# Prefetch order of raw operand tiles in the cell pipeline `run_cells`

A Trainium2 kernel in Tile, reviewed for correctness before it was run.

## The reference

~~~python
import jax, jax.numpy as jnp
from jax import lax
import numpy as np
D_MODEL = 1024
BATCH = 1
SEQ = 1024
DEPTH = 1
GLA_HEADS = 4
GLA_DK = 128
GLA_DV = 256
GLA_KW = GLA_HEADS * GLA_DK
GLA_VW = GLA_HEADS * GLA_DV
GATE_RANK = 16
GATE_NORMALIZER = 16.0
GLA_CHUNK = 64
CONV_WIDTH = 1024
CONV_GROUPS = 8
CONV_K = 3
PLE_DIM = 256
EPS = 1e-6
SPLITS = [GLA_KW, GLA_KW, GLA_VW, GLA_VW, GATE_RANK,
          CONV_WIDTH, CONV_WIDTH, CONV_WIDTH, CONV_WIDTH,
          D_MODEL, D_MODEL]
IN_COLS = sum(SPLITS)
kernel_name = "hybrid_gla_shortconv_gated_merge"
def rms_norm(x, g):
    xf = x.astype(jnp.float32)
    y = xf * lax.rsqrt(jnp.mean(xf * xf, axis=-1, keepdims=True) + EPS)
    return (y * g.astype(jnp.float32)).astype(x.dtype)
def gla_chunked(q, k, v, gk):
    bsz, s, h, dk = q.shape
    dv = v.shape[-1]
    n = s // GLA_CHUNK
    def to_chunks(t):
        return t.astype(jnp.float32).reshape(bsz, n, GLA_CHUNK, h, t.shape[-1]).transpose(1, 0, 3, 2, 4)
    q, k, v, gk = to_chunks(q) * (dk ** -0.5), to_chunks(k), to_chunks(v), to_chunks(gk)
    b = jnp.cumsum(gk, axis=3)
    b_last = b[:, :, :, -1:, :]
    q_in = q * jnp.exp(b)
    k_in = k * jnp.exp(-b)
    k_dec = k * jnp.exp(b_last - b)
    causal = jnp.tril(jnp.ones((GLA_CHUNK, GLA_CHUNK), dtype=bool))
    a = jnp.where(causal, jnp.einsum('nbhid,nbhjd->nbhij', q_in, k_in), 0.0)
    o_intra = jnp.einsum('nbhij,nbhjv->nbhiv', a, v)
    decay = jnp.exp(b_last[:, :, :, 0, :])
    def step(state, xs):
        q_n, k_n, v_n, d_n = xs
        o_n = jnp.einsum('bhcd,bhdv->bhcv', q_n, state)
        state = d_n[..., None] * state + jnp.einsum('bhcd,bhcv->bhdv', k_n, v_n)
        return state, o_n
    state0 = jnp.zeros((bsz, h, dk, dv), jnp.float32)
    _, o_inter = lax.scan(step, state0, (q_in, k_dec, v, decay))
    o = o_intra + o_inter
    return o.transpose(1, 0, 3, 2, 4).reshape(bsz, s, h, dv)
def causal_dwconv(u, w):
    s = u.shape[1]
    u_pad = jnp.pad(u, ((0, 0), (CONV_K - 1, 0), (0, 0)))
    y = w[0] * u_pad[:, 0:s, :]
    for j in range(1, CONV_K):
        y = y + w[j] * u_pad[:, j:j + s, :]
    return y
def setup_inputs(seed: int = 0) -> dict:
    key = jax.random.key(seed)
    ks = jax.random.split(key, 20)
    nrm = lambda k, shape, scale: jax.random.normal(k, shape, jnp.float32) * scale
    gain = lambda k, shape: 1.0 + 0.05 * jax.random.normal(k, shape, jnp.float32)
    return {
        "x": nrm(ks[0], (BATCH, SEQ, D_MODEL), 1.0),
        "p": nrm(ks[1], (DEPTH, BATCH, SEQ, PLE_DIM), 1.0),
        "norm_mix_g": gain(ks[2], (DEPTH, D_MODEL)),
        "w_in": nrm(ks[3], (DEPTH, D_MODEL, IN_COLS), D_MODEL ** -0.5),
        "b_merge": nrm(ks[4], (DEPTH, 2 * D_MODEL), 0.02),
        "w_gk2": nrm(ks[5], (DEPTH, GATE_RANK, GLA_KW), GATE_RANK ** -0.5),
        "b_gk": nrm(ks[6], (DEPTH, GLA_KW), 0.02),
        "gla_norm_g": gain(ks[7], (DEPTH, GLA_DV)),
        "conv_w": nrm(ks[8], (DEPTH, CONV_K, CONV_WIDTH), CONV_K ** -0.5),
        "w_branch_a": nrm(ks[9], (DEPTH, GLA_VW, D_MODEL), GLA_VW ** -0.5),
        "w_branch_c": nrm(ks[10], (DEPTH, CONV_WIDTH, D_MODEL), CONV_WIDTH ** -0.5),
        "w_out": nrm(ks[11], (DEPTH, D_MODEL, D_MODEL), D_MODEL ** -0.5),
        "norm_ple_g": gain(ks[12], (DEPTH, D_MODEL)),
        "w_ple_gate": nrm(ks[13], (DEPTH, D_MODEL, D_MODEL), D_MODEL ** -0.5),
        "w_ple_proj": nrm(ks[14], (DEPTH, PLE_DIM, D_MODEL), PLE_DIM ** -0.5),
        "norm_final_g": gain(ks[15], (D_MODEL,)),
    }
def reference(x, p, norm_mix_g, w_in, b_merge, w_gk2, b_gk, gla_norm_g, conv_w,
              w_branch_a, w_branch_c, w_out, norm_ple_g, w_ple_gate, w_ple_proj,
              norm_final_g):
    bsz, s, _ = x.shape
    idx = np.cumsum(SPLITS)[:-1].tolist()
    for i in range(DEPTH):
        h = rms_norm(x, norm_mix_g[i])
        proj = jnp.einsum('bsd,dc->bsc', h, w_in[i])
        (q, k, v, z_a, gk_low, cb, cc, xc, z_c, g_a, g_c) = jnp.split(proj, idx, axis=-1)
        gk = jax.nn.log_sigmoid((jnp.einsum('bsr,rk->bsk', gk_low, w_gk2[i]) + b_gk[i]).astype(jnp.float32)) / GATE_NORMALIZER
        o = gla_chunked(q.reshape(bsz, s, GLA_HEADS, GLA_DK),
                        k.reshape(bsz, s, GLA_HEADS, GLA_DK),
                        v.reshape(bsz, s, GLA_HEADS, GLA_DV),
                        gk.reshape(bsz, s, GLA_HEADS, GLA_DK))
        o = rms_norm(o, gla_norm_g[i]).reshape(bsz, s, GLA_VW).astype(x.dtype)
        y_a = jnp.einsum('bsv,vd->bsd', o * jax.nn.silu(z_a), w_branch_a[i])
        u = causal_dwconv(cc * xc, conv_w[i])
        y_c = jnp.einsum('bsc,cd->bsd', (cb * u) * jax.nn.silu(z_c), w_branch_c[i])
        b_ga, b_gc = b_merge[i][:D_MODEL], b_merge[i][D_MODEL:]
        merged = jax.nn.sigmoid(g_a + b_ga) * y_a + jax.nn.sigmoid(g_c + b_gc) * y_c
        x = x + jnp.einsum('bsd,de->bse', merged, w_out[i])
        ple_gate = jax.nn.sigmoid(jnp.einsum('bsd,de->bse', rms_norm(x, norm_ple_g[i]), w_ple_gate[i]))
        x = x + ple_gate * jnp.einsum('bsq,qd->bsd', p[i], w_ple_proj[i])
    return rms_norm(x, norm_final_g)
_drawn_inputs = setup_inputs
def setup_inputs(seed=0):
    import zlib
    import numpy as np
    out = dict(_drawn_inputs(seed))
    spreads = {}
    factors = {'b_merge': 8.0, 'b_gk': 8.0, 'gla_norm_g': 4.133, 'norm_ple_g': 21.285}
    for name, (base, spread) in spreads.items():
        noise = np.random.default_rng([zlib.crc32(name.encode()), seed]).standard_normal(out[name].shape)
        drawn = base * np.exp(spread * noise) if base else spread * noise
        out[name] = __import__('jax').numpy.asarray(drawn.astype(out[name].dtype))
    for name, factor in factors.items():
        out[name] = (out[name] * factor).astype(out[name].dtype)
    return out
~~~

## The kernel before

This version deadlocked:

~~~text
DeadlockException: Deadlock detected!
Tile v1raw0_847 (needed by I-848, InstDMACopy from kernel.py::214) is waiting for a slot of tag 'raw' of pool 'bp' (bufs=4); all of that tag's slots are held by v0raw0_803, v0raw1_805, v2raw0_798, v2raw1_800.
If the tiles on a line above must be live at the same time, raise bufs= for their tag or give some of them another tag.
  line 864, in kernel: with _tile.TileContext(nc, schedule_with_timeline_sim=True) as tc:
~~~

~~~python
from contextlib import ExitStack
import concourse.bass as bass
import concourse.tile as tile
from concourse import mybir
from concourse.masks import make_identity
from concourse._compat import with_exitstack
F32 = mybir.dt.float32
F32R = mybir.dt.float32r
BF16 = mybir.dt.bfloat16
I32 = mybir.dt.int32
AF = mybir.ActivationFunctionType
ALU = mybir.AluOpType
P = 128
D = 1024
SEQ = 1024
HALF = 512
H = 4
DV = 256
CH = 64
NP = HALF // P
EPS = 1e-6
RING = 8
@with_exitstack
def kernel_body(
    ctx: ExitStack,
    tc: tile.TileContext,
    x: bass.AP,
    wc: bass.AP,
    wb: bass.AP,
    wgl: bass.AP,
    wgk2: bass.AP,
    wpe: bass.AP,
    pT: bass.AP,
    vecs: bass.AP,
    gmb: bass.AP,
    gbc: bass.AP,
    tri: bass.AP,
    out: bass.AP,
):
    nc = tc.nc
    PS = bass.MemoryType.PSUM
    tt = nc.vector.tensor_tensor
    stt = nc.vector.scalar_tensor_tensor
    act = nc.scalar.activation
    def f(ap):
        return ap.bitcast(F32)
    def phase(name):
        return tc.tile_pool(name=name, bufs=1, reuse_waits="tile")
    cp = ctx.enter_context(tc.tile_pool(name="cp", bufs=1))
    rp = ctx.enter_context(tc.tile_pool(name="rp", bufs=1))
    bp = ctx.enter_context(tc.tile_pool(name="bp", bufs=1))
    sm = ctx.enter_context(tc.tile_pool(name="sm", bufs=4))
    psm = ctx.enter_context(tc.tile_pool(name="psm", bufs=1, space=PS))
    psx = ctx.enter_context(tc.tile_pool(name="psx", bufs=1, space=PS))
    pso = ctx.enter_context(tc.tile_pool(name="pso", bufs=2, space=PS))
    dr = ctx.enter_context(tc.tile_pool(name="dr", bufs=1, space=bass.MemoryType.DRAM))
    ident = cp.tile([P, P], F32, name="ident")
    make_identity(nc, ident)
    mhalf = cp.tile([P, 1], F32, name="mhalf")
    nc.gpsimd.memset(mhalf, -0.5)
    trim = cp.tile([P, P], I32, name="trim")
    vec = cp.tile([P, 62], F32, name="vec")
    dcs = cp.tile([P, H, 2, NP, 2], F32, name="dcs")
    dds = cp.tile([P, H, 2, NP], F32, name="dds")
    junk = cp.tile([P, D], BF16, name="junk")
    bgk = vec[:, 0:4]
    bga = vec[:, 4:12]
    bgc = vec[:, 12:20]
    gple = vec[:, 44:52]
    ggla = vec[:, 60:62]
    cw = vec[:, 20:44].rearrange("p (j k) -> p j k", k=8)
    def dram(name, *shape):
        return dr.tile([P, *shape], F32, name=name)
    ped = [dram(f"ped{b}", D) for b in range(8)]
    s1d = [dram(f"s1d{c}", 512) for c in range(4)]
    cd = [[dram(f"cd{h}_{i}", HALF) for i in range(2)] for h in range(H)]
    qkd = [[dram(f"qkd{h}_{i}", NP, 5 * P) for i in range(2)] for h in range(H)]
    vd = [[dram(f"vd{h}_{i}", NP, 2, DV) for i in range(2)] for h in range(H)]
    szd = [[dram(f"szd{h}_{i}", NP, 2, P) for i in range(2)] for h in range(H)]
    od = [[dram(f"od{i}_{kh}", 4, HALF) for kh in range(2)] for i in range(2)]
    ud = [[dram(f"ud{i}_{kh}", 4, HALF) for kh in range(2)] for i in range(2)]
    gad = [[dram(f"gad{k}_{i}", HALF) for i in range(2)] for k in range(8)]
    gcd = [[dram(f"gcd{k}_{i}", HALF) for i in range(2)] for k in range(8)]
    mcd = [[dram(f"mcd{k}_{i}", HALF) for i in range(2)] for k in range(8)]
    md = [dram(f"md{i}", 2, 2, 2, 4, P) for i in range(2)]
    x2d = [dram(f"x2d{b}", D) for b in range(8)]
    gd = [[dram(f"gd{p}_{q}", 2, 4, P) for q in range(2)] for p in range(4)]
    load = nc.sync.dma_start
    store = nc.sync.dma_start
    def split(hi, lo, src):
        nc.scalar.copy(hi, src)
        tt(lo, src, f(hi), op=ALU.subtract)
    pinned = [False]
    def pin(ins):
        if pinned[0]:
            tc.keep_in_program_order(ins)
    def mm(*a, **kw):
        pin(nc.tensor.matmul(*a, skip_group_check=True, **kw))
    def transpose(o, i):
        pin(nc.tensor.transpose(o, i, ident))
    def mm3(acc, ahi, alo, bhi, blo, start, stop):
        mm(acc, ahi, bhi, start=start, stop=False)
        mm(acc, ahi, blo, start=False, stop=False)
        mm(acc, alo, bhi, start=False, stop=stop)
    woven = []
    def weave(gen, after=1):
        woven.append([after, gen])
    def tick():
        for e in list(woven):
            e[0] -= 1
            while e[0] <= 0:
                n = next(e[1], None)
                if n is None:
                    woven.remove(e)
                    break
                e[0] = n
    def finish_woven():
        while woven:
            tick()
    turn = [0]
    def bank(name):
        i = turn[0] % 5
        turn[0] += 1
        return psm.tile([P, 512], F32, tag=f"m{i}", name=name)
    def slot(k, s, name, shape=(4, 512), dtype=F32R):
        return rp.tile([P, *shape], dtype, tag=f"r{k}{s}", name=name)
    def resident(name, k, src):
        hi, lo = slot(k, "h", f"{name}{k}hi"), slot(k, "l", f"{name}{k}lo")
        for c in range(2):
            cs = slice(2 * c, 2 * c + 2)
            split(hi[:, cs, :], lo[:, cs, :], src[:, cs, :])
        return hi, lo
    def combine(dst, a, b, op):
        for c in range(2):
            cs = slice(2 * c, 2 * c + 2)
            tt(dst[:, cs, :], a[:, cs, :], b[:, cs, :], op=op)
    def build(name, side, q, again=None):
        res = [None] * 7
        def put(k, src):
            res[k] = resident(name, k, src)
        if side == "A":
            def s1():
                combine(q[0], q[0], q[1], ALU.subtract)
                combine(q[1], q[1], q[2], ALU.add)
                put(1, q[1])
            def s2():
                combine(q[1], q[2], q[0], ALU.subtract)
                put(2, q[1])
            def s5():
                combine(q[3], q[3], q[1], ALU.subtract)
                put(5, q[3])
            steps = [lambda: put(0, q[0]), s1, s2, lambda: put(3, q[3]), lambda: put(4, q[0]), s5,
                     lambda: put(6, q[2])]
        else:
            t = {}
            def t0():
                t["a"] = q(0)
                t["b"] = q(1)
                put(0, t["a"])
            def t1():
                t["c"] = q(2)
                combine(t["a"], t["b"], t["a"], ALU.subtract)
                put(1, t["a"])
            def t2():
                t["d"] = q(3)
                combine(t["a"], t["c"], t["a"], ALU.subtract)
                put(2, t["a"])
            def t3():
                put(3, t["d"])
                combine(t["d"], t["d"], t["a"], ALU.subtract)
                t["b"] = q(1)
            def t4():
                combine(t["b"], t["c"], t["b"], ALU.subtract)
                put(4, t["b"])
            steps = [t0, t1, t2, t3, t4, lambda: put(5, t["c"]), lambda: put(6, t["d"])]
        return res, steps
    def ring_steps(name, side, raw):
        keep = {}
        def put(src):
            hi = bp.tile([P, 4, P], F32R, tag="whi", name=f"{name}hi", bufs=RING)
            lo = bp.tile([P, 4, P], F32R, tag="wlo", name=f"{name}lo", bufs=RING)
            split(hi, lo, src)
            return hi, lo
        def two(key, a, b, op=ALU.subtract):
            t = bp.tile([P, 4, P], F32, tag="T", name=f"{name}{key}", bufs=3)
            tt(t, a(), b(), op=op)
            keep[key] = t
            return put(t)
        r = lambda n, i: lambda: raw()[n][:, i]
        k = lambda key: lambda: keep[key]
        if side == "A":
            a11, a21, a12, a22 = r(0, 0), r(0, 1), r(1, 0), r(1, 1)
            return [lambda: put(a11()), lambda: two("S1", a21, a22, ALU.add), lambda: two("S2", k("S1"), a11),
                    lambda: put(a12()), lambda: two("S3", a11, a21), lambda: two("S4", a12, k("S2")),
                    lambda: put(a22())]
        b11, b12, b22, b21 = r(0, 0), r(0, 1), r(1, 0), r(1, 1)
        return [lambda: put(b11()), lambda: two("T1", b12, b11), lambda: two("T2", b22, k("T1")),
                lambda: put(b21()), lambda: two("T3", b22, b12), lambda: put(b22()),
                lambda: two("T4", b21, k("T2"))]
    cells = []
    class Cell:
        def __init__(self, name, side, src, res, cons, prods=range(7), begin=None, after=None, s5=None, c22=None,
                     s1=None):
            self.name, self.side, self.src, self.res, self.cons = name, side, src, res, cons
            self.prods, self.begin, self.after = list(prods), begin, after
            self.s5, self.c22, self.s1 = s5, c22, s1
            self.raw, self.ring = None, {}
            cells.append(self)
        def load(self):
            if self.raw is None:
                self.raw = []
                for n in range(2):
                    t = bp.tile([P, 2, 4, P], F32, tag="raw", name=f"{self.name}raw{n}", bufs=4)
                    load(t, self.src[n])
                    self.raw.append(t)
                self.steps = ring_steps(self.name, self.side, lambda: self.raw)
        def prep(self, k):
            if k not in self.ring:
                self.load()
                self.ring[k] = self.steps[k]()
        def product(self, k, acc, start):
            self.prep(k)
            shi, slo = self.ring[k]
            rhi, rlo = self.res[k]
            for kt in range(4):
                mm3(acc, shi[:, kt, :], slo[:, kt, :], rhi[:, kt, :], rlo[:, kt, :], start and kt == 0, kt == 3)
                if kt % 2 == 1:
                    tick()
        def run(self, nxt):
            todo = [k for k in (nxt.prods if nxt else [])]
            n = len(self.prods)
            if self.begin:
                self.begin()
            X = V = Y = s5 = u2 = None
            for at, k in enumerate(self.prods):
                if k == 0:
                    X = bank(f"{self.name}X")
                    self.product(0, X, True)
                    Y = bank(f"{self.name}Y")
                    nc.scalar.copy(Y, X)
                elif k == 1:
                    if Y is None:
                        Y = bank(f"{self.name}Y")
                        nc.scalar.copy(Y, self.s1())
                    V = bank(f"{self.name}V")
                    self.product(1, V, True)
                    if self.s5:
                        s5 = self.s5(V)
                    else:
                        s5 = bp.tile([P, 512], F32, tag="s5", name=f"{self.name}s5")
                        nc.scalar.copy(s5, V)
                elif k == 2:
                    self.product(2, Y, False)
                    u2 = bp.tile([P, 512], F32, tag="u2", name=f"{self.name}u2")
                    nc.scalar.copy(u2, Y)
                    tt(V, V, u2, op=ALU.add)
                elif k == 3:
                    self.product(3, X, False)
                    self.cons(0, 0, X)
                elif k == 4:
                    self.product(4, Y, False)
                    c22 = self.c22() if self.c22 else bp.tile([P, 512], F32, tag="c22", name=f"{self.name}c22")
                    tt(c22, Y, s5, op=ALU.add)
                    self.cons(1, 1, c22)
                elif k == 5:
                    self.product(5, V, False)
                    self.cons(0, 1, V)
                elif k == 6:
                    self.product(6, Y, False)
                    self.cons(1, 0, Y)
                upto = len(todo) * (at + 1) // n
                for kk in todo[len(todo) * at // n:upto]:
                    nxt.prep(kk)
                if self.after:
                    self.after(at)
    def run_cells(cs, more=()):
        cs, more = list(cs), list(more)
        seq = cs + more
        for n, c in enumerate(cs):
            if n + 2 < len(seq):
                seq[n + 2].load()
            c.run(seq[n + 1] if n + 1 < len(seq) else None)
    evs = ExitStack()
    ep = evs.enter_context(phase("ev"))
    def ev(name):
        return ep.tile([P, 512], F32, tag="ev", name=name, bufs=3)
    def rstd_of(ms, name, ms2=None, tag="rstd"):
        r = sm.tile([P, 1], F32, tag=tag, name=name)
        if ms2 is None:
            nc.gpsimd.tensor_scalar(r, ms, EPS, None, op0=ALU.add)
        else:
            nc.gpsimd.tensor_scalar(r, ms, ms2, EPS, op0=ALU.add, op1=ALU.add)
        nc.gpsimd.tensor_tensor(r, r, mhalf, op=ALU.pow)
        return r
    def rows(b):
        return slice(b * P, (b + 1) * P)
    def gate_cons(c, bias, dst):
        def cons(i, j, src):
            k = 2 * c + j
            t = ev(f"g{k}_{i}")
            act(t, src, AF.Sigmoid, bias=bias[:, k:k + 1])
            store(dst[k][i], t)
        return cons
    def merge_c(c):
        def cons(i, j, src):
            k = 2 * c + j
            g, t = ev(f"gc{k}_{i}"), ev(f"mc{k}_{i}")
            load(g, gcd[k][i])
            tt(t, src, g, op=ALU.mult)
            store(mcd[k][i], t)
        return cons
    def merge_a(c, pool):
        def cons(i, j, src):
            k = 2 * c + j
            g = pool.tile([P, 512], F32, tag="ga", name=f"ga{k}_{i}", bufs=2)
            m = pool.tile([P, 512], F32, tag="mc", name=f"mcl{k}_{i}", bufs=2)
            load(g, gad[k][i])
            load(m, mcd[k][i])
            tt(g, src, g, op=ALU.mult)
            tt(g, g, m, op=ALU.add)
            store(md[i][:, :, k // 4, :, k % 4, :], g.rearrange("p (a b t) -> p a b t", a=2, b=2))
        return cons
    W = {}
    for n, name in enumerate([f"v{h}" for h in range(4)] + ["q0", "k0", "q1", "k1"] + [f"za{h}" for h in range(4)]
                             + [f"{m}{g}" for g in range(4) for m in ("cc", "xc", "zc", "cb")]
                             + [f"ga{c}" for c in range(4)] + [f"gc{c}" for c in range(4)]
                             + [f"yc{c}" for c in range(4)] + [f"ya{c}" for c in range(4)]):
        W[name] = [wc[n, 0], wc[n, 1]]
    hres = [None] * 7
    zero = bp.tile([P, 512], F32R, tag="c22", name="zero")
    nc.vector.memset(f(zero), 0.0)
    warm = [bank(f"warm{i}") for i in range(5)]
    for _ in range(2):
        for w in warm:
            mm(w, zero[:, 0:P], zero, start=True, stop=True)
    with phase("prep0") as pool:
        pr_ = slot(1, "h", "pTraw", (2, SEQ), F32)
        wr_ = slot(1, "l", "wperaw", (2, D), F32)
        load(pr_, pT)
        load(wr_, wpe)
        xs = [slot(5 + n // 2, "hl"[n % 2], f"x0_{n}", (2, D), F32) for n in range(4)]
        xt = [xs[st // 2][:, st % 2, :] for st in range(8)]
        load(vec, vecs)
        gB = pool.tile([P, D], F32, name="gB")
        load(gB, gmb)
        for st in range(4):
            load(xt[st], x[rows(st), :])
        pre = [Cell(f"ga{c}p", "B", W[f"ga{c}"], hres, gate_cons(c, bga, gad), prods=(0, 3)) for c in range(4)]
        pre[0].load()
        pre[1].load()
        for st in range(4, 8):
            load(xt[st], x[rows(st), :])
        load(trim, tri)
        pth, ptl = slot(2, "h", "pThi", (2, SEQ)), slot(2, "l", "pTlo", (2, SEQ))
        wph, wpl = slot(4, "h", "wpehi", (2, D)), slot(4, "l", "wpelo", (2, D))
        for hh in range(2):
            cs = slice(hh * 512, (hh + 1) * 512)
            split(wph[:, :, cs], wpl[:, :, cs], wr_[:, :, cs])
            split(pth[:, :, cs], ptl[:, :, cs], pr_[:, :, cs])
        q = [pool.tile([P, 4, HALF], F32, name=f"hq{i}") for i in range(4)]
        quad = {(0, 0): q[0], (1, 0): q[1], (1, 1): q[2], (0, 1): q[3]}
        def prep_x(st):
            ms = sm.tile([P, 1], F32, tag="ms", name=f"ms_x{st}")
            act(junk, xt[st], AF.Square, scale=1.0 / 32.0, accum_out=ms)
            r = rstd_of(ms, f"r_x{st}")
            stt(xt[st], xt[st], r[:, 0:1], gB, op0=ALU.mult, op1=ALU.mult)
            for kh in range(2):
                pt = pso.tile([P, 4, P], F32, tag="o", name=f"pt_x{st}_{kh}")
                for k in range(4):
                    kk = 4 * kh + k
                    transpose(pt[:, k, :], xt[st][:, kk * P:(kk + 1) * P])
                nc.scalar.copy(quad[st // 4, kh][:, :, (st % 4) * P:(st % 4 + 1) * P], pt)
        def pe_block(b):
            for c in range(2):
                acc = bank(f"pe{b}_{c}")
                for kt in range(2):
                    mm3(acc, pth[:, kt, rows(b)], ptl[:, kt, rows(b)], wph[:, kt, c * 512:(c + 1) * 512],
                        wpl[:, kt, c * 512:(c + 1) * 512], kt == 0, kt == 1)
                t = ev(f"pe{b}_{c}")
                nc.scalar.copy(t, acc)
                store(ped[b][:, c * 512:(c + 1) * 512], t)
        hb, steps = build("h", "A", q)
        def step(k):
            steps[k]()
            hres[k] = hb[k]
        for st in range(4):
            pe_block(st)
            prep_x(st)
        step(0)
        step(3)
        for st in range(4, 8):
            pe_block(st)
            prep_x(st)
        def first_two(c0, c1):
            xb = {}
            for c in (c0, c1):
                xb[c] = bank(f"{c.name}X")
                c.product(0, xb[c], True)
                t = ev(f"{c.name}s1")
                nc.scalar.copy(t, xb[c])
                store(s1d[pre.index(c)], t)
            for c in (c0, c1):
                c.product(3, xb[c], False)
                c.cons(0, 0, xb[c])
        first_two(pre[0], pre[1])
        for k in (1, 2):
            step(k)
        first_two(pre[2], pre[3])
        for k in (4, 6, 5):
            step(k)
    pinned[0] = True
    nc.vector.tensor_scalar(ggla, ggla, float(P) ** -0.5, None, op0=ALU.mult)
    with phase("v") as qp:
        def v_cons(h):
            def cons(i, j, src):
                if j == 1 and i == 1:
                    t = src
                else:
                    t = ev(f"vt{h}_{i}_{j}")
                    nc.scalar.copy(t, src)
                def flip():
                    pt = pso.tile([P, 4, P], F32, tag="o", name=f"pt_v{h}_{i}_{j}")
                    for s in range(4):
                        transpose(pt[:, s, :], t[:, s * P:(s + 1) * P])
                    hi = qp.tile([P, 4, P], F32R, tag="vhi", name=f"vhi{h}_{i}_{j}")
                    lo = qp.tile([P, 4, P], F32R, tag="vlo", name=f"vlo{h}_{i}_{j}")
                    split(hi, lo, pt)
                    js = slice(j * P, (j + 1) * P)
                    store(vd[h][i][:, :, 0, js], f(hi))
                    store(vd[h][i][:, :, 1, js], f(lo))
                    return
                    yield
                weave(flip(), 2)
            return cons
        def decays():
            smask = qp.tile([P, HALF], F32, name="smask")
            nc.gpsimd.memset(smask, 1.0)
            nc.gpsimd.memset(smask.rearrange("p (c t) -> p c t", t=CH)[:, :, 0:1], 0.0)
            graw = qp.tile([P, 8, 16], F32, name="graw")
            load(graw, wgl)
            gdif = qp.tile([P, 4, 16], F32, name="gdif")
            tt(gdif, graw[:, 4:8, :], graw[:, 0:4, :], op=ALU.subtract)
            glw = qp.tile([P, 12, 2, 32], F32R, name="glw")
            for i in range(2):
                split(glw[:, 0:8, i, 0:16], glw[:, 0:8, i, 16:32], graw)
                split(glw[:, 8:12, i, 0:16], glw[:, 8:12, i, 16:32], gdif)
            g2raw = qp.tile([64, 512], F32, name="g2raw")
            load(g2raw, wgk2)
            g2hi = qp.tile([64, 512], F32R, name="g2hi")
            g2lo = qp.tile([64, 512], F32R, name="g2lo")
            split(g2hi, g2lo, g2raw)
            yield 2
            for half in range(2):
                ops = ((0, 0), (4, 3)) if half == 0 else ((0, 1), (8, 6))
                lowp = psx.tile([P, 512], F32, tag="x", name=f"lowp{half}")
                n = 0
                for g0, k in ops:
                    for kt in range(4):
                        gl = glw[:, g0 + kt, :, :].rearrange("p a b -> p (a b)")
                        for s in range(2):
                            mm(lowp[:64], gl, hres[k][s][:, kt, :], start=n == 0, stop=n == 15)
                            n += 1
                low = qp.tile([64, 512], F32R, tag="low", name=f"low{half}")
                nc.scalar.copy(low, lowp[:64])
                tt(low[32:64], lowp[32:64], f(low[32:64]), op=ALU.subtract)
                yield 2
                t1 = qp.tile([P, H, HALF], F32, tag="t1", name=f"t1_{half}")
                c = qp.tile([P, H, HALF], F32, tag="c4", name=f"c4_{half}")
                for h in range(H):
                    zp = pso.tile([P, 512], F32, tag="o", name=f"zp{half}_{h}")
                    cs = slice(h * P, (h + 1) * P)
                    mm(zp, g2hi[:, cs], low, start=True, stop=False)
                    mm(zp, g2lo[:32, cs], low[:32], start=False, stop=True)
                    act(t1[:, h, :], zp, AF.Abs, bias=bgk[:, h:h + 1])
                    nc.vector.tensor_scalar(c[:, h, :], zp, bgk[:, h:h + 1], 0.0, op0=ALU.add, op1=ALU.min)
                    yield 2
                act(t1, t1, AF.Exp, scale=-1.0)
                act(t1, t1, AF.Ln, bias=1.0)
                for h in range(H):
                    tt(t1[:, h, :], t1[:, h, :], c[:, h, :], op=ALU.subtract)
                    nc.vector.tensor_tensor_scan(c[:, h, :], smask, t1[:, h, :], 0.0, op0=ALU.mult, op1=ALU.add)
                    store(cd[h][half], c[:, h, :])
                yield 6
        vs = [Cell(f"v{h}", "B", W[f"v{h}"], hres, v_cons(h)) for h in range(4)]
        vs[0].begin = lambda: weave(decays(), 1)
        qks = []
        for hp in range(2):
            qks.append(Cell(f"q{hp}", "B", W[f"q{hp}"], hres, None))
            qks.append(Cell(f"k{hp}", "B", W[f"k{hp}"], hres, None))
        run_cells(vs, qks[:2])
        finish_woven()
    with phase("qk") as qp:
        ex = lambda o, i_, sg: act(o, i_, AF.Exp, scale=sg / 16.0)
        def get_c(h, i, what):
            c = qp.tile([P, HALF], F32, tag="c", name=f"c{what}{h}_{i}", bufs=2)
            load(c, cd[h][i])
            return c.rearrange("p (n c t) -> p n c t", c=2, t=CH)
        def q_cons(hp):
            def cons(i, j, src):
                h = 2 * hp + j
                nm = f"{h}_{i}"
                c4 = get_c(h, i, "q")
                Q = qp.tile([P, NP, 4, CH], F32, tag="Q", name=f"Q{nm}")
                d = qp.tile([P, NP, CH], F32, tag="kd", name=f"kd{nm}")
                dc = dcs[:, h, i]
                tt(d, c4[:, :, 0, :], c4[:, :, 0, CH - 1:CH].to_broadcast([P, NP, CH]), op=ALU.subtract)
                ex(Q[:, :, 0:4:3, :], c4, -1.0)
                ex(Q[:, :, 2, :], d, -1.0)
                ex(dc, c4[:, :, :, CH - 1], -1.0)
                tt(dds[:, h, i], dc[:, :, 0], dc[:, :, 1], op=ALU.mult)
                q4 = src.rearrange("p (n c t) -> p n c t", c=2, t=CH)
                tt(Q[:, :, 0:4:2, :], q4[:, :, 0:1, :].to_broadcast([P, NP, 2, CH]), Q[:, :, 0:4:2, :], op=ALU.mult)
                tt(Q[:, :, 3, :], q4[:, :, 1, :], Q[:, :, 3, :], op=ALU.mult)
                tt(Q[:, :, 1, :], Q[:, :, 3, :], dc[:, :, 0:1].to_broadcast([P, NP, CH]), op=ALU.mult)
                hi = qp.tile([P, NP, P], F32R, tag="qdh", name=f"qdh{nm}")
                lo = qp.tile([P, NP, P], F32R, tag="qdl", name=f"qdl{nm}")
                Qf = Q.rearrange("p n s t -> p n (s t)")
                split(hi, lo, Qf[:, :, 0:P])
                store(qkd[h][i][:, :, 0:P], f(hi))
                store(qkd[h][i][:, :, P:2 * P], f(lo))
                store(qkd[h][i][:, :, 2 * P:3 * P], Qf[:, :, P:2 * P])
            return cons
        def k_cons(hp):
            def cons(i, j, src):
                h = 2 * hp + j
                nm = f"{h}_{i}"
                c4 = get_c(h, i, "k")
                kk = qp.tile([P, NP, 4, CH], F32, tag="kk", name=f"kk{nm}")
                dc = dcs[:, h, i]
                tt(kk[:, :, 0:4:3, :], c4, c4[:, :, :, CH - 1:CH].to_broadcast([P, NP, 2, CH]), op=ALU.subtract)
                ex(kk[:, :, 0:4:3, :], kk[:, :, 0:4:3, :], 1.0)
                ex(kk[:, :, 1, :], c4[:, :, 1, :], 1.0)
                k4 = src.rearrange("p (n c t) -> p n c t", c=2, t=CH)
                tt(kk[:, :, 0, :], k4[:, :, 0, :], kk[:, :, 0, :], op=ALU.mult)
                tt(kk[:, :, 1:4:2, :], k4[:, :, 1:2, :].to_broadcast([P, NP, 2, CH]), kk[:, :, 1:4:2, :],
                   op=ALU.mult)
                tt(kk[:, :, 2, :], kk[:, :, 0, :], dc[:, :, 1:2].to_broadcast([P, NP, CH]), op=ALU.mult)
                store(qkd[h][i][:, :, 3 * P:5 * P], kk.rearrange("p n s t -> p n (s t)"))
            return cons
        for hp in range(2):
            qks[2 * hp].cons, qks[2 * hp + 1].cons = q_cons(hp), k_cons(hp)
        def za_cons(h):
            def cons(i, j, src):
                t = ev(f"sz{h}_{i}_{j}")
                act(t, src, AF.Sigmoid)
                stt(t, src, ggla[:, j:j + 1], t, op0=ALU.mult, op1=ALU.mult)
                store(szd[h][i][:, :, j, :], t.rearrange("p (n t) -> p n t", t=P))
            return cons
        zas = [Cell(f"za{h}", "B", W[f"za{h}"], hres, za_cons(h)) for h in range(4)]
        run_cells(qks, zas[:2])
    with phase("conv") as vp:
        convs = []
        for g in range(4):
            t, u = [], []
            def cc_begin(g=g, t=t, u=u):
                for j in range(2):
                    t.append(vp.tile([P, SEQ + 2], F32, tag=f"t{j}", name=f"t{g}_{j}"))
                    u.append(vp.tile([P, SEQ], F32, tag=f"u{j}", name=f"u{g}_{j}"))
                    nc.gpsimd.memset(t[j][:, 0:2], 0.0)
            def cc_cons(i, j, src, t=t):
                nc.scalar.copy(t[j][:, 2 + i * HALF:2 + (i + 1) * HALF], src)
            done = {0: 0, 1: 0}
            def xc_cons(i, j, src, g=g, t=t, u=u, done=done):
                ts = t[j][:, 2 + i * HALF:2 + (i + 1) * HALF]
                tt(ts, src, ts, op=ALU.mult)
                done[j] += 1
                if done[j] == 2:
                    k = 2 * g + j
                    nc.vector.tensor_scalar(u[j], t[j][:, 0:SEQ], cw[:, 0, k:k + 1], None, op0=ALU.mult)
                    stt(u[j], t[j][:, 1:SEQ + 1], cw[:, 1, k:k + 1], u[j], op0=ALU.mult, op1=ALU.add)
                    stt(u[j], t[j][:, 2:SEQ + 2], cw[:, 2, k:k + 1], u[j], op0=ALU.mult, op1=ALU.add)
            def zc_cons(i, j, src, g=g, u=u):
                s = ev(f"s{g}_{i}_{j}")
                us = u[j][:, i * HALF:(i + 1) * HALF]
                act(s, src, AF.Sigmoid)
                tt(s, src, s, op=ALU.mult)
                tt(us, us, s, op=ALU.mult)
            def cb_cons(i, j, src, g=g, u=u):
                k = 2 * g + j
                us = u[j][:, i * HALF:(i + 1) * HALF]
                tt(us, src, us, op=ALU.mult)
                store(ud[i][k // 4][:, k % 4, :], us)
            for m, cons in (("cc", cc_cons), ("xc", xc_cons), ("zc", zc_cons), ("cb", cb_cons)):
                convs.append(Cell(f"{m}{g}", "B", W[f"{m}{g}"], hres, cons, begin=cc_begin if m == "cc" else None))
        def s1_of(c):
            def get():
                t = ev(f"s1l{c}")
                load(t, s1d[c])
                return t
            return get
        gas = [Cell(f"ga{c}", "B", W[f"ga{c}"], hres, gate_cons(c, bga, gad), prods=(1, 2, 4, 5, 6), s1=s1_of(c))
               for c in range(4)]
        run_cells(zas + convs, gas[:2])
    def attend(hp, ap, every):
        its = [(pr, 2 * hp + i) for pr in range(2 * NP) for i in range(2)]
        n, LAG = len(its), 3
        ins, ogs, scores, S, Sp = {}, {}, {}, {}, {}
        for i in range(2):
            h = 2 * hp + i
            S[h] = ap.tile([P, DV], F32, tag=f"S{i}", name=f"S{h}")
            Sp[h] = (ap.tile([P, DV], F32R, tag=f"Sh{i}", name=f"Sh{h}"),
                     ap.tile([P, DV], F32R, tag=f"Sl{i}", name=f"Sl{h}"))
        def fetch(it):
            pr, h = its[it]
            nm = f"{h}_{pr}"
            qk = ap.tile([P, 5 * P], F32R, tag="qkl", name=f"qkl{nm}", bufs=3)
            v = ap.tile([P, 2, DV], F32R, tag="vl", name=f"vl{nm}", bufs=3)
            sz = ap.tile([P, 2, P], F32, tag="szl", name=f"szl{nm}", bufs=5)
            load(f(qk), qkd[h][pr // NP][:, pr % NP])
            load(f(v), vd[h][pr // NP][:, pr % NP])
            load(sz, szd[h][pr // NP][:, pr % NP])
            ins[it] = qk, v, sz
        def step_a(it, X):
            pr, h = its[it]
            qk = f(ins[it][0])
            mm(X[:, 0:P], qk[:, 3 * P:4 * P], qk[:, 2 * P:3 * P], start=True, stop=True)
            if pr < 2 * NP - 1:
                transpose(X[:, P:2 * P], qk[:, 4 * P:5 * P])
        def read_a(it, X):
            pr, h = its[it]
            nm = f"{h}_{pr}"
            a = aTf[it % 2]
            nc.vector.copy_predicated(a, trim, X[:, 0:P])
            ke = None
            if pr < 2 * NP - 1:
                ke = (ap.tile([P, P], F32R, tag="keh", name=f"keh{nm}", bufs=2),
                      ap.tile([P, P], F32R, tag="kel", name=f"kel{nm}", bufs=2))
                split(*ke, X[:, P:2 * P])
            aT = (ap.tile([P, P], F32R, tag="aTh", name=f"aTh{nm}", bufs=2),
                  ap.tile([P, P], F32R, tag="aTl", name=f"aTl{nm}", bufs=2))
            split(*aT, a)
            scores[it] = aT, ke
        def step_b(it):
            pr, h = its[it]
            nm = f"{h}_{pr}"
            aT, ke = scores.pop(it)
            qk, v, _ = ins[it]
            vv = (v[:, 0, :], v[:, 1, :])
            op = pso.tile([P, 512], F32, tag="o", name=f"op{nm}")
            if pr > 0:
                mm3(op[:, 0:DV], qk[:, 0:P], qk[:, P:2 * P], *Sp[h], True, False)
            mm3(op[:, 0:DV], *aT, *vv, pr == 0, True)
            if ke is not None:
                mm3(op[:, DV:], *ke, *vv, True, True)
            ms = sm.tile([P, 1], F32, tag="ms", name=f"oms{nm}")
            act(junk[:, 0:DV], op[:, 0:DV], AF.Square, scale=float(P) ** -0.5 / 16.0, accum_out=ms)
            r = rstd_of(ms, f"or{nm}")
            if ke is not None:
                if pr == 0:
                    nc.vector.tensor_copy(S[h], op[:, DV:])
                else:
                    stt(S[h], S[h], dds[:, h, pr // NP, pr % NP:pr % NP + 1], op[:, DV:], op0=ALU.mult, op1=ALU.add)
                split(*Sp[h], S[h])
            og = ap.tile([P, DV], F32, tag="og", name=f"og{nm}", bufs=3)
            act(og, op[:, 0:DV], AF.Copy, scale=r[:, 0:1])
            ogs[it] = og
        def step_c(it, X):
            og = ogs.pop(it)
            for j in range(2):
                transpose(X[:, (2 + j) * P:(3 + j) * P], og[:, j * P:(j + 1) * P])
        def read_c(it, X):
            pr, h = its[it]
            o = ap.tile([P, 2, P], F32, tag="oT", name=f"oT{h}_{pr}", bufs=2)
            tt(o, X[:, 256:512].rearrange("p (j t) -> p j t", j=2), ins.pop(it)[2], op=ALU.mult)
            k = 2 * h % 4
            store(od[pr // NP][h // 2][:, k:k + 2, pr % NP * P:(pr % NP + 1) * P], o)
        fetch(0)
        fetch(1)
        yield 2
        for s in range(n + LAG):
            if s + 2 < n:
                fetch(s + 2)
            if s < n or s >= LAG:
                X = psx.tile([P, 512], F32, tag="x", name=f"X{hp}_{s}")
                if s >= LAG:
                    step_c(s - LAG, X)
                if s < n:
                    step_a(s, X)
                    read_a(s, X)
                if s >= LAG:
                    read_c(s - LAG, X)
            if 1 <= s <= n:
                step_b(s - 1)
            yield every
    def both(ap):
        yield from attend(0, ap, 2)
        yield from attend(1, ap, 2)
    gcs = [Cell(f"gc{c}", "B", W[f"gc{c}"], hres, gate_cons(c, bgc, gcd)) for c in range(4)]
    ures, ores = [None] * 7, [None] * 7
    ycs = [Cell(f"yc{c}", "B", W[f"yc{c}"], ures, merge_c(c)) for c in range(4)]
    with phase("att") as ap:
        aTf = [ap.tile([P, P], F32, name=f"aT{i}") for i in range(2)]
        for a in aTf:
            nc.gpsimd.memset(a, 0.0)
        gas[0].begin = lambda: weave(both(ap), 1)
        run_cells(gas + gcs[:3], [gcs[3], ycs[0]])
        finish_woven()
    def quads(pool, name, src):
        q = []
        for n, s in enumerate(src):
            t = pool.tile([P, 4, 512], F32, tag=f"f{n}", name=f"{name}q{n}")
            load(t, s)
            q.append(t)
        return q
    def switch(cell, name, side, pool, src, res):
        if side == "A":
            b, steps = build(name, side, quads(pool, name, src))
        else:
            def get(n):
                t = pool.tile([P, 4, 512], F32, tag="f", name=f"{name}q{n}", bufs=3)
                load(t, src[n])
                return t
            b, steps = build(name, side, get)
        def after(k):
            steps[k]()
            res[k] = b[k]
        cell.after = after
    def aq(d):
        return [d[0][0], d[1][0], d[1][1], d[0][1]]
    with phase("sw1") as pool:
        switch(gcs[3], "u", "A", pool, aq(ud), ures)
        run_cells([gcs[3]], ycs[:2])
    yas = [Cell(f"ya{c}", "B", W[f"ya{c}"], ores, None) for c in range(4)]
    with phase("sw2") as pool:
        switch(ycs[3], "o", "A", pool, aq(od), ores)
        run_cells(ycs, yas[:2])
    wres, gres = [None] * 7, [None] * 7
    outs = []
    for p in range(4):
        outs.append(Cell(f"out{p}", "A", [md[p // 2][:, p % 2, 0], md[p // 2][:, p % 2, 1]], wres, None))
    with phase("sw3") as pool:
        for c in range(4):
            yas[c].cons = merge_a(c, pool)
        switch(yas[3], "wo", "B", pool, [wb[0, n] for n in range(4)], wres)
        run_cells(yas, outs[:1])
    evs.close()
    with phase("late") as lp:
        def make_out(p, cell):
            xt, ms, gr = [], [], []
            seen = [0, 0]
            def begin():
                for i in (1, 0):
                    xt.insert(0, lp.tile([P, D], F32, tag=f"x2{i}", name=f"x2_{p}_{i}"))
                    load(xt[0], x[rows(2 * p + i), :])
                for i in range(2):
                    ms.append(sm.tile([P, 2], F32, tag="ms2", name=f"ms2_{p}_{i}"))
                    gr.append(lp.tile([P, 2, 4, P], F32, tag=f"gr{i}", name=f"gr{p}_{i}"))
            def flip(i, r):
                xn = lp.tile([P, D], F32, tag="xn", name=f"xn{p}_{i}")
                nc.vector.tensor_scalar(xn, xt[i], r[:, 0:1], None, op0=ALU.mult)
                yield 2
                for qq in range(2):
                    pt = pso.tile([P, 4, P], F32, tag="o", name=f"pt_g{p}_{i}_{qq}")
                    for k in range(4):
                        kk = 4 * qq + k
                        transpose(pt[:, k, :], xn[:, kk * P:(kk + 1) * P])
                    tt(gr[qq][:, i], pt, gple[:, 4 * qq:4 * qq + 4, None].to_broadcast([P, 4, P]), op=ALU.mult)
                    if i == 1:
                        store(gd[p][qq], gr[qq])
                    yield 1
            def finish(i, j):
                js = slice(j * 512, (j + 1) * 512)
                act(junk[:, 0:512], xt[i][:, js], AF.Square, scale=1.0 / 32.0, accum_out=ms[i][:, j:j + 1])
                seen[i] += 1
                if seen[i] == 2:
                    store(x2d[2 * p + i], xt[i])
                    r = rstd_of(ms[i][:, 0:1], f"rg{p}_{i}", ms[i][:, 1:2], tag="rg")
                    weave(flip(i, r), 2)
            def s5(V):
                tt(xt[1][:, 512:], V, xt[1][:, 512:], op=ALU.add)
                return xt[1][:, 512:]
            def cons(i, j, src):
                if (i, j) != (1, 1):
                    js = slice(j * 512, (j + 1) * 512)
                    tt(xt[i][:, js], src, xt[i][:, js], op=ALU.add)
                finish(i, j)
            cell.begin, cell.s5, cell.c22, cell.cons = begin, s5, lambda: xt[1][:, 512:], cons
        for p in range(4):
            make_out(p, outs[p])
        gts = [Cell(f"gt{p}", "A", gd[p], gres, None) for p in range(4)]
        with phase("sw4") as pool:
            switch(outs[3], "wg", "B", pool, [wb[1, n] for n in range(4)], gres)
            run_cells(outs, gts[:1])
        with phase("fin") as gp:
            gf = gp.tile([P, D], F32, tag="gf", name="gfin")
            load(gf, gbc)
            def make_gate(p, cell):
                seen = [0, 0]
                xt, pe, ms = [], [], []
                def begin():
                    for i in range(2):
                        xt.append(gp.tile([P, D], F32, tag="x3", name=f"x3_{p}_{i}", bufs=3))
                        pe.append(gp.tile([P, D], F32, tag="pe", name=f"pe{p}_{i}", bufs=2))
                        ms.append(sm.tile([P, 2], F32, tag="ms3", name=f"ms3_{p}_{i}"))
                        load(xt[i], x2d[2 * p + i])
                        load(pe[i], ped[2 * p + i])
                def cons(i, j, src):
                    js = slice(j * 512, (j + 1) * 512)
                    act(src, src, AF.Sigmoid)
                    tt(pe[i][:, js], src, pe[i][:, js], op=ALU.mult)
                    tt(xt[i][:, js], xt[i][:, js], pe[i][:, js], op=ALU.add)
                    act(junk[:, 0:512], xt[i][:, js], AF.Square, scale=1.0 / 32.0, accum_out=ms[i][:, j:j + 1])
                    seen[i] += 1
                    if seen[i] == 2:
                        r = rstd_of(ms[i][:, 0:1], f"rf{p}_{i}", ms[i][:, 1:2])
                        stt(xt[i], xt[i], r[:, 0:1], gf, op0=ALU.mult, op1=ALU.mult)
                        store(out[rows(2 * p + i), :], xt[i])
                cell.begin, cell.cons = begin, cons
            for p in range(4):
                make_gate(p, gts[p])
            run_cells(gts)
            finish_woven()
def _lay_out(inp):
    import numpy as np
    a = {n: np.asarray(v) for n, v in inp.items()}
    w = a["w_in"][0]
    o = np.cumsum([0, 512, 512, 1024, 1024, 16, 1024, 1024, 1024, 1024, 1024, 1024])
    q, k, v, za, gl, cb, cc, xc, zc, ga, gc = (w[:, o[i]:o[i + 1]] for i in range(11))
    col = lambda m, n: m[:, n * 256:n * 256 + 256]
    cells = [col(v, h) for h in range(4)]
    for hp in range(2):
        cells += [col(q, hp), col(k, hp)]
    cells += [col(za, h) for h in range(4)]
    for g in range(4):
        cells += [col(m, g) for m in (cc, xc, zc, cb)]
    for m in (ga, gc, a["w_branch_c"][0], a["w_branch_a"][0]):
        cells += [col(m, c) for c in range(4)]
    def quads(m):
        n = m.shape[1] // 2
        t = lambda r, c: m[r * 512:r * 512 + 512, c * n:c * n + n].reshape(4, 128, n).transpose(1, 0, 2)
        return t(0, 0), t(0, 1), t(1, 1), t(1, 0)
    wc = np.stack([np.stack([np.stack(quads(m)[0:2], 1), np.stack(quads(m)[2:4], 1)]) for m in cells])
    wb = np.stack([np.stack(quads(a[n][0])) for n in ("w_out", "w_ple_gate")])
    pcol = lambda t: t.reshape(-1, 128).T
    vecs = np.concatenate([pcol(a["b_gk"][0]), pcol(a["b_merge"][0]),
                           a["conv_w"][0].reshape(3, 8, 128).transpose(2, 0, 1).reshape(128, 24),
                           pcol(a["norm_ple_g"][0]), pcol(a["norm_mix_g"][0]), pcol(a["gla_norm_g"][0])], axis=1)
    return {
        "x": a["x"][0],
        "wc": wc,
        "wb": wb,
        "wgl": gl.reshape(8, 128, 16).transpose(1, 0, 2),
        "wgk2": np.concatenate([a["w_gk2"][0]] * 4),
        "wpe": a["w_ple_proj"][0].reshape(2, 128, 1024).transpose(1, 0, 2),
        "pT": a["p"][0, 0].T.reshape(2, 128, 1024).transpose(1, 0, 2),
        "vecs": vecs,
        "gmb": np.broadcast_to(a["norm_mix_g"][0], (128, 1024)),
        "gbc": np.broadcast_to(a["norm_final_g"], (128, 1024)),
        "tri": np.triu(np.ones((128, 128), np.int32)),
    }
def kernel(**inputs):
    import numpy as _np
    import concourse.bacc as _bacc
    import concourse.tile as _tile
    from concourse import mybir as _mybir
    from concourse.bass_utils import run_bass_kernel_spmd as _run
    nc = _bacc.Bacc("TRN2", target_bir_lowering=False, num_devices=1, dynamic_dma_scratch_size=1024)
    arrays, args = {}, []
    for name, a in _lay_out(inputs).items():
        a = _np.ascontiguousarray(a)
        arrays[f"in_{name}_dram"] = a
        args.append(nc.dram_tensor(f"in_{name}_dram", a.shape, _mybir.dt.from_np(a.dtype), kind="ExternalInput").ap())
    args.append(nc.dram_tensor("out_0_dram", (SEQ, D), F32, kind="ExternalOutput").ap())
    with _tile.TileContext(nc, schedule_with_timeline_sim=True) as tc:
        kernel_body(tc, *args)
    r = _run(nc, [arrays], core_ids=[0])
    return _np.asarray(r.results[0]["out_0_dram"]).reshape(1, SEQ, D)
~~~

## The change

The kernel runs Strassen-style 256-wide "cells" one after another. While one cell multiplies, the next cell's split operands are prepared and the raw tiles of the cell after that are loaded. The change makes `run_cells` call `load()` on the current cell, the next one and the one after, in that order, before each run. A phase that starts cold then hands its four `raw` slots to the cells needed first, and the third cell's load takes slots as they come free. Cells already loaded are skipped by the `if self.raw is None` test.

~~~diff
--- before.py
+++ after.py
@@ -276,10 +276,10 @@
     def run_cells(cs, more=()):
         cs, more = list(cs), list(more)
         seq = cs + more
         for n, c in enumerate(cs):
-            if n + 2 < len(seq):
-                seq[n + 2].load()
+            for m in seq[n:n + 3]:
+                m.load()
             c.run(seq[n + 1] if n + 1 < len(seq) else None)
     evs = ExitStack()
     ep = evs.enter_context(phase("ev"))
     def ev(name):
~~~

## The check

The check is the build for the chip, then a run in the instruction-level simulator with its race detector on. The run must end, and the outputs must be finite and agree with the reference within bounds. The ways it can end:

A. it passes
B. a data race: two accesses to the same memory (SBUF, PSUM or DRAM) that nothing orders, a PSUM bank conflict among them
C. a semaphore race: a wait that different increments can meet, or an increment or clear that is not ordered with a wait and can change what the wait sees
D. deadlock or hang: instructions wait on each other for ever, whether the build finds the cycle, the simulator stops, or the run times out
E. NaN or inf turns up in an output or on the way
F. wrong values: finite, but they differ from the reference by more than the check allows
G. a read of memory that was never written or still holds another tile's data, or an access out of bounds
H. the build refuses the kernel: no space, an operand or instruction that the hardware rules do not allow, or a check of the builder such as low-precision accumulation
I. the chip stops the program with an error

## The review, before the run

**The reported deadlock.** Tag `raw` has four slots and each cell takes two.
- Before the change, v2 was loaded ahead of v0 and v1. `v1.prep(0)` then needed slots held by v0 and v2, and the order of `whi` first writes kept v0 from finishing.
- Now v0 and v1 get the four slots and v2's load waits for v0's `raw`. That is freed by v0's steps 4 and 6, and none of those steps depends on v2.
- The load is traced early, but other ready work, such as the `wgl` load and the `vd` stores, may be scheduled past it.
- From n=1 on, the tiles to be freed have all their readers traced earlier.

**Other slot counts.**
- `whi`/`wlo`: v0 and v1 interleave; at most 7 to 8 are live against `RING = 8`. Safe.
- `T`, 3 slots: at most T2 of both cells plus one more are live. Safe.
- `qkl` (3) and `szl` (5): `fetch(s+2)` is traced before `step_b(s-1)` and `read_c(s-3)`, which free its slots. Neither depends on that fetch, so it only waits.
- `x2{i}`: the load for p+1 waits for `flip(1)` of p, which does not need it. Safe.
- SBUF: about 181 KB is fixed. The largest phase pair, late plus sw4, adds about 45 KB and fits. The change adds no tiles.

**PSUM.** `nc.scalar.copy(Y, X)` followed by `start=False` products needs written-bits set over the whole bank. The `warm` matmuls set them on all five banks, and later users write full banks. The skill's PSUM page says ScalarE and VectorE writes leave the bits alone, so the seed is added to. Safe.

**DRAM hand-offs under the look-ahead.** Tile orders a load only after stores traced before it, so each prefetch from kernel-written DRAM must be traced after its producers.
- `wc` weights are inputs. Safe.
- `ud`, `od`, `cd`, `qkd`, `vd`, `szd`: producers are traced in earlier phases or drained by `finish_woven()`. Safe.
- `gts`: gt0 is loaded before out2 runs, and the flips that write `gd[0]` are ticked out during out1. gt3 is loaded after gt0's run, which ticks out out3's flips. Safe.
- **`outs[0]` is not safe.** In `run_cells(yas, outs[:1])`, seq is ya0, ya1, ya2, ya3, out0. At n=2 the slice `seq[n:n + 3]` is ya2, ya3, out0, so `out0.load()` is traced before ya2 runs.

**The `md` read, worked out.**
- `merge_a` stores `md[i][:, :, k // 4, :, k % 4, :]` with `k = 2 * c + j`. Half 0 comes from ya0 and ya1; half 1 comes from ya2 and ya3.
- out0's sources are `md[0][:, 0, 0]` and `md[0][:, 0, 1]`. The second is entirely half 1, and no store into it has been traced when the load is traced.
- Tile sees a read followed by later writes, so it makes ya2's stores wait for the load. It cannot turn the load into a consumer of those stores.
- `out0raw1` therefore receives 128×1024 values of never-written DRAM, which the simulator holds as NaN.
- A later load alone would not cure it. `ya3.run(out0)` calls `nxt.prep` after ya3's first product, before ya3 has stored anything, and S1 needs `a22` from half 1.
- The old `seq[n + 2].load()` had the same look-ahead here, but that build stopped at the v phase and never reached it.

From there NaN goes through `two("S1", a21, a22, ALU.add)` and `split` into out0's matmuls, then into x2 and the output rows of p=0.

The place that deserves the least trust is the prefetch of out0 across the ya to out boundary. A simulator that names the cause might call it an unwritten read. Because these never-written DRAM bytes are held as NaN, NaN on the way is the likelier first report.

A 6%, B 3%, C 1%, D 11%, E 52%, F 8%, G 16%, H 2%, I 1%

Forecast: E

## The result

The version produced NaN or inf.

~~~text
NonfiniteError: md0_190 has 131072 nan elements, 100%
~~~

## The repair

A later version passed the same check. Against the failing version:

~~~diff
--- before.py
+++ after.py
@@ -197,7 +197,6 @@
         return [lambda: put(b11()), lambda: two("T1", b12, b11), lambda: two("T2", b22, k("T1")),
                 lambda: put(b21()), lambda: two("T3", b22, b12), lambda: put(b22()),
                 lambda: two("T4", b21, k("T2"))]
-    cells = []
     class Cell:
         def __init__(self, name, side, src, res, cons, prods=range(7), begin=None, after=None, s5=None, c22=None,
                      s1=None):
@@ -205,7 +204,7 @@
             self.prods, self.begin, self.after = list(prods), begin, after
             self.s5, self.c22, self.s1 = s5, c22, s1
             self.raw, self.ring = None, {}
-            cells.append(self)
+            self.late = 0
         def load(self):
             if self.raw is None:
                 self.raw = []
@@ -228,7 +227,7 @@
                     tick()
         def run(self, nxt):
             todo = [k for k in (nxt.prods if nxt else [])]
-            n = len(self.prods)
+            n, late = len(self.prods), nxt.late if nxt else 0
             if self.begin:
                 self.begin()
             X = V = Y = s5 = u2 = None
@@ -268,9 +267,9 @@
                 elif k == 6:
                     self.product(6, Y, False)
                     self.cons(1, 0, Y)
-                upto = len(todo) * (at + 1) // n
-                for kk in todo[len(todo) * at // n:upto]:
-                    nxt.prep(kk)
+                if at >= late:
+                    for kk in todo[len(todo) * (at - late) // (n - late):len(todo) * (at - late + 1) // (n - late)]:
+                        nxt.prep(kk)
                 if self.after:
                     self.after(at)
     def run_cells(cs, more=()):
@@ -278,7 +277,8 @@
         seq = cs + more
         for n, c in enumerate(cs):
             for m in seq[n:n + 3]:
-                m.load()
+                if not m.late:
+                    m.load()
             c.run(seq[n + 1] if n + 1 < len(seq) else None)
     evs = ExitStack()
     ep = evs.enter_context(phase("ev"))
@@ -728,11 +728,13 @@
     outs = []
     for p in range(4):
         outs.append(Cell(f"out{p}", "A", [md[p // 2][:, p % 2, 0], md[p // 2][:, p % 2, 1]], wres, None))
+    outs[0].late = 5
     with phase("sw3") as pool:
         for c in range(4):
             yas[c].cons = merge_a(c, pool)
         switch(yas[3], "wo", "B", pool, [wb[0, n] for n in range(4)], wres)
         run_cells(yas, outs[:1])
+    outs[0].late = 0
     evs.close()
     with phase("late") as lp:
         def make_out(p, cell):
~~~

## Which parts matter

Each of these was run through the same check:

- only the part of the repair at lines 208 to 208 (from `cells.append(self)`) of the failing version: produced NaN or inf, as before
- only the part of the repair at lines 731 to 736 (from `with phase("sw3") as pool:`) of the failing version: produced NaN or inf, as before
- the repair without its part at lines 200 to 200 (from `cells = []`) of the failing version: passed the check
- the repair without its part at lines 271 to 273 (from `upto = len(todo) * (at + 1) // n`) of the failing version: produced NaN or inf, as before
- the repair without its part at lines 281 to 281 (from `m.load()`) of the failing version: produced NaN or inf, as before
- the repair without its part at lines 731 to 736 (from `with phase("sw3") as pool:`) of the failing version: produced NaN or inf, as before

## Why

**The fault.** In `run_cells`, the loop `for m in seq[n:n + 3]:` calls `m.load()` two cells ahead. That is only right when the cell's source is a kernel input or was stored by code traced earlier. `outs[0]` reads `md[0][:, 0, 0]` and `md[0][:, 0, 1]`, which the cells just before it write.

The call is `run_cells(yas, outs[:1])`, so seq is ya0, ya1, ya2, ya3, out0. At n=2 the slice is ya2, ya3, out0, and out0's two loads are traced before ya2 runs.

`merge_a` stores to `md[i][:, :, k // 4, :, k % 4, :]` with `k = 2 * c + j`. Cells ya0 and ya1 give k 0 to 3, which is half 0. Cells ya2 and ya3 give k 4 to 7, which is half 1. At n=2 half 0 is fully stored in trace order and half 1 has no store at all.

Tile orders conflicting accesses to the same memory by the order in which they are traced. The stores into half 1 come later, so they can only be made to wait for the read. The load gets never-written DRAM, which the simulator holds as NaN.

**The arithmetic.** One slice such as `md[0][:, 0, 1]` is 128 × 2 × 4 × 128 = 131072 elements. That is exactly the count in "md0_190 has 131072 nan elements, 100%". All of it being NaN fits half 1 at n=2, where nothing had been stored.

**Age of the fault.** The earlier `seq[n + 2].load()` also reached out0 at n=2. That build stopped on the `raw` slots, so the read never ran. The change cleared that deadlock and let the older fault show.

**The repair.** Three parts act together, and the runs without each of them produced NaN or inf:
- `outs[0].late = 5` marks the cell. Without lines 731 to 736, every `late` stays 0.
- `if not m.late:` keeps `run_cells` from loading it early.
- `if at >= late:` holds back the preparation. Without it, `ya3.run(out0)` calls `nxt.prep(0)` at at=0. That calls `load()` while k 6 and 7 are still unstored.

The value 5 fits the code. With all seven products, the consumer calls come at k=3 (0,0), k=4 (1,1), k=5 (0,1) and k=6 (1,0). out0 reads only `md[0]`, so i=0. Both i=0 stores of ya3 are traced by the time prep runs at at=5. The slices then prepare three operands at at=5 and four at at=6.

This is a cure: the load is traced after all its producers, so Tile can order it behind them, and the later version passed the value check too.

**What has nothing to do with it.** Removing `cells = []` is cleanup; the repair without that part passed. The default `self.late = 0` does nothing alone (that run still produced NaN or inf), but the guards need the attribute. By the code, nothing later consults out0's `late` in a way that changes work, so `outs[0].late = 0` looks like tidiness; dropping it alone was not run. Values of `late` other than 0 and 5 were not run.

## On a chip

It would do harm: by the code, out0 would read whatever the DRAM buffer held before ya2 and ya3 stored into it, and output rows 0 to 255 would be computed from stale bytes. No error would be expected, since nothing shown makes the chip check for unwritten DRAM; this rests on the code and was not run on a chip.

## The review in hindsight

The review was right, and the deciding step was writing out the sequence at the phase boundary: "At n=2 the slice `seq[n:n + 3]` is ya2, ya3, out0, so `out0.load()` is traced before ya2 runs." It then used `k = 2 * c + j` to show that half 1 had no store traced by then, and gave the size as "128×1024 values", the count in the message.

It also saw that "A later load alone would not cure it", because `nxt.prep` in ya3's run would still load out0 before ya3 had stored anything. The run without lines 271 to 273 bears this out.

One small difference is where the NaN is named. The review followed it into `out0raw1` and the matmuls, while the tool reported it in `md0_190`, the source of the load. The letter is unaffected.

## What to carry to other kernels

When a prefetch runs some steps ahead, list for each prefetched item who writes its source, and check that every such store is traced before the load. Under Tile, a load traced before the stores is treated as an earlier read, and no later wait repairs it. Write out the sequence at each phase boundary, where inputs stop being kernel arguments and become the kernel's own results. Look for every path that triggers the load: here the explicit look-ahead and the operand preparation both had to be held back. A build that stopped on a deadlock says nothing about how the code behind it would run.
